# A change to a kernel

A Trainium2 kernel in raw Bass. Each change is traced through the code before it is run; then its result is given, and at the end why.

## The inputs

From the reference program:

~~~python
D_MODEL = 1024
BATCH = 1
SEQ = 512
DEPTH = 2
HEAD_DIM = 64
SWA_HEADS = 6
SWA_WIDTH = SWA_HEADS * HEAD_DIM
DILATED_BRANCHES = ((128, 1), (512, 4), (2048, 16))
SWA_BLOCK = 128
S5_CHANNELS = 256
S5_GROUP = 16
S5_GROUPS = S5_CHANNELS // S5_GROUP
S5_STATE = 64
S5_DT_MIN = 1e-3
S5_DT_MAX = 1e-1
MLA_HEADS = 6
MLA_NOPE = 64
MLA_ROPE = 32
MLA_QK = MLA_NOPE + MLA_ROPE
MLA_V = 64
MLA_WIDTH = MLA_HEADS * MLA_V
MLA_Q_LORA = 256
MLA_KV_LORA = 128
ROPE_THETA = 10000.0
ATTN_BLOCK = 128
D_MIX = SWA_WIDTH + S5_CHANNELS + MLA_WIDTH
IN_SPLITS = (SWA_WIDTH, SWA_WIDTH, SWA_WIDTH, S5_CHANNELS, MLA_Q_LORA, MLA_KV_LORA, MLA_ROPE)
IN_COLS = 3 * SWA_WIDTH + S5_CHANNELS + MLA_Q_LORA + MLA_KV_LORA + MLA_ROPE
T5_BUCKETS = 32
T5_MAX_DISTANCE = 2048
PEER_KEYS = 128
PEER_EXPERTS = PEER_KEYS * PEER_KEYS
PEER_HEADS = 8
PEER_TOPK = 16
PEER_DKEY = 256
PEER_BLOCK = 128
EPS = 1e-6
kernel_name = "hybrid_swa_s5_mla_peer_trunk"
~~~

The reference program's inputs, by name, type and shape:

~~~text
x: float32 [1, 512, 1024]
c: float32 [1, 1024]
w_in: float32 [2, 1024, 1824]
w_out: float32 [2, 1024, 1024]
mix_gain: float32 [2, 1024]
norm1_gain: float32 [2, 1024]
norm2_gain: float32 [2, 1024]
w_ada: float32 [2, 1024, 6144]
b_ada: float32 [2, 6144]
rel_bias: float32 [6, 32]
swa_q_gain: float32 [2, 64]
swa_k_gain: float32 [2, 64]
mla_q_lora_gain: float32 [2, 256]
mla_kv_lora_gain: float32 [2, 128]
w_uq: float32 [2, 256, 576]
w_ukv: float32 [2, 128, 768]
mla_q_gain: float32 [2, 96]
mla_k_gain: float32 [2, 96]
s5_a_re: float32 [2, 16, 64]
s5_a_im: float32 [2, 16, 64]
s5_b_re: float32 [2, 16, 64, 16]
s5_b_im: float32 [2, 16, 64, 16]
s5_c_re: float32 [2, 16, 16, 64]
s5_c_im: float32 [2, 16, 16, 64]
s5_d: float32 [2, 256]
s5_log_dt: float32 [2, 16]
w_glu: float32 [2, 256, 256]
b_glu: float32 [2, 256]
peer_wq: float32 [2, 1024, 2048]
peer_subkeys: float32 [2, 8, 2, 128, 128]
peer_u: float32 [2, 16384, 1024]
peer_v: float32 [2, 16384, 1024]
~~~

## The kernel

This version passes the check below. Parts that the changes do not touch are left out, as marked.

~~~python
import math
from contextlib import ExitStack
import numpy as np
import concourse.bass as bass
from concourse import mybir
ALU = mybir.AluOpType
ACT = mybir.ActivationFunctionType
AX = mybir.AxisListType
F32 = mybir.dt.float32
I32 = mybir.dt.int32
U32 = mybir.dt.uint32
P = 128
D = 1024
KD = D // P
S = 512
T = S // P
DEPTH = 2
TILES = DEPTH * T
# ... lines 19 to 21 left out
S5C = 256
GROUPS = 16
STATE = 64
GC = 16
SJ = GROUPS * STATE // P
NOPE = 64
ROPE = 32
HALFR = ROPE // 2
QK = NOPE + ROPE
QLORA = 256
KVLORA = 128
KEYS = 128
EXPERTS = KEYS * KEYS
# ... lines 35 to 40 stand in the diff
DIAGS = 4
HALF = P // 2
EPS = 1e-6
BUCKETS = 32
MAXDIST = 2048
BRANCHES = ((128, 1), (512, 4), (2048, 16))
NEG = -1e30
LOWEST = -3e38
HIGHEST = 3e38
GELU_S = math.sqrt(0.044715)
GELU_T = math.sqrt(2.0 / math.pi)
ROUND = 1.5 * 2.0 ** 23
ROUND13 = 1.5 * 2.0 ** 10
# ... lines 54 to 57 left out
WIDE = 256
CHUNK = KD * WIDE
ADA_W = CHUNK + WIDE
# ... lines 61 to 68 left out
def constants():
# ... lines 70 to 73 left out
    mult = sum(((dist >= 0) & (dist % dil == 0) & (dist <= window)).astype(np.float32)
               for window, dil in BRANCHES)
# ... lines 76 to 93 left out
    pack[:, CP_LIST:CP_LIST + TOPK] = np.arange(TOPK)
# ... lines 95 to 105 left out
        ins.then_inc(sem, 1)
        return n
    def __call__(self, ins, sem=None):
        n = self.mark(ins, sem)
        self.eng.wait_ge(sem or self.own, n)
class Feed:
    def __init__(self, work):
        self.work = work
        self.due = next(work, None)
    def upto(self, step):
        while self.due is not None and self.due <= step:
            self.due = next(self.work, None)
ADA_IN = {0: (0, 1, 2, 4, 3), 1: (5,), T - 1: (0, 1), T: (2, 4, 3), T + 1: (5,)}
# ... lines 119 to 134 stand in the diff
    order = []
    for j in range(TILES):
        ada = [("ada", l, 4 * r + c) for l, r in ada_rows(j) for c in range(4)]
        wi = [("wi", j, i) for i in range(8)]
        if j == 0:
            order += ada[:8] + wi[:1] + ada[8:12] + wi[1:5] + ada[12:13] + wi[5:7] + ada[13:14] + wi[7:] + ada[14:16]
            order += [("glu", j, 0), ("uk", j, 0)] + ada[16:]
        else:
            order += wi + ada + [("glu", j, 0), ("uk", j, 0)]
        order += [("wo", j, i) for i in range(4)] + [("wq", j, i) for i in range(8)]
    return order
def build(nc, a, out):
    outer = ExitStack()
    with outer:
# ... lines 149 to 151 left out
        def place(name, shape, dt=F32, offset=None):
            nonlocal top
            size = -(-4 * math.prod(shape[1:]) // 32) * 32
            if offset is None:
                offset = top
                top += size
            assert offset + size <= CEILING, (name, offset, size)
            return nc.alloc_sbuf_tensor_at(name, shape, dt, offset=offset)
# ... lines 160 to 181 left out
        ADP = place("ADP", [P, WIDE])
        IDX = place("IDX", [P, 2, SLOTS], U32)
        GATE = place("GATE", [P, 2, SLOTS])
        G1C = place("G1C", [P, DEPTH, KD])
        MODC = place("MODC", [P, 2, 2, KD])
        MAG = place("MAG", [P, DEPTH, SJ])
        CAR = place("CAR", [P, 2, SJ])
        V0 = place("V0", [P, 24])
        RS = place("RS", [P, 24])
        NT = place("NT", [P, 24])
        VN = place("VN", [P, 2])
        RN = place("RN", [P, 2])
        NMX = place("NMX", [P, 4])
# ... lines 195 to 201 stand in the diff
        base = top
        ZB = [place(f"ZB{i}", [P, 4, P], offset=base + 2048 * i) for i in range(7)]
        YT, SQ5, G5, YB = (place(s, [P, 2, P], offset=base + 1024 * i) for i, s in enumerate(("YT", "SQ5", "G5", "YB")))
        PB = place("PB", [P, 2, S], offset=base)
        PT = place("PT", [P, 2, S], offset=base + 4096)
        BM = place("BM", [P, 2, S], offset=base + 8192)
        QTS = place("QTS", [P, 3, P], offset=base + 12288)
        SQ = place("SQ", [P, D], offset=base + 14336)
        QTM = place("QTM", [QK, HEADS, P], offset=base + 14336)
        CT = place("CT", [P, 3, P], offset=base + 18432)
        QM = place("QM", [P, HEADS, QK], offset=base + 19968)
        KC = place("KC", [P, HEADS, QK], offset=base + 22272)
        UT = place("UT", [P, 2, P], offset=base + 24576)
        PRJ = place("PRJ", [P, 1184], offset=base + 25600)
        R7 = place("R7", [P, 7, ROPE], offset=base + 30336)
        HM = place("HM", [P, D], offset=base + 31232)
        KR = place("KR", [P, 1, ROPE], offset=base + 35328)
        BRI = place("BRI", [P, 2, SJ, 32], offset=base + 18432)
        BBS = place("BBS", [P, 2, SJ, 32], offset=base + 20480)
        BT = place("BT", [P, SJ, 32], offset=base + 22528)
        S5P = place("S5P", [P, 3, SJ], offset=base + 36608)
        STP = place("STP", [P, P], offset=base + 35456)
        K5 = place("K5", [P, 20, SJ], offset=base + 35968)
        SC = place("SC", [P, 2 * PH, KEYS], offset=base)
        T1 = place("T1", [P, 2 * PH, TOPK], offset=base + 8192)
        I1 = place("I1", [P, 2 * PH, TOPK], U32, offset=base + 9216)
# ... lines 228 to 238 stand in the diff
        sel = nc.alloc_sbuf_tensor_at("sel", [BUCKETS + 2, HEADS + 1], F32, offset=FLOOR + 2560)
        flip = nc.alloc_sbuf_tensor_at("flip", [P, P], F32, offset=FLOOR + 2592)
        wr = nc.alloc_sbuf_tensor_at("wr", [HEADS + 1, TOEP], F32, offset=FLOOR + 3136)
        ccol = nc.alloc_sbuf_tensor_at("ccol", [P, 3, KD], F32, offset=FLOOR + 5696)
        BMr = nc.alloc_sbuf_tensor_at("BMr", [P, HEADS + 1, S], F32, offset=FLOOR + 8192)
        WF = nc.alloc_sbuf_tensor_at("WF", [P, FIRST, ADA_W], F32, offset=FLOOR + 24576)
        PS = outer.enter_context(nc.psum_tensor("PS", [P, 8, 512], F32))
        toep = nc.dram_tensor("toep", (HEADS + 1, TOEP), F32, kind="Internal").ap()
        bmd = nc.dram_tensor("bmd", (HEADS + 1, P, S), F32, kind="Internal").ap()
        xmid = nc.dram_tensor("xmid", (TILES, P, D), F32, kind="Internal").ap()
        xend = nc.dram_tensor("xend", (T, P, D), F32, kind="Internal").ap()
        dve_step, act_step, route_step = sem("dve_step"), sem("act_step"), sem("route_step")
        consts, bias_in, lp_in, s5b_in, gb_in = (sem(s) for s in ("consts", "bias_in", "lp_in", "s5b_in", "gb_in"))
# ... lines 252 to 258 left out
        w_done = sem("w_done")
# ... lines 260 to 263 left out
        u_ev, bu_mm, rotated, prod, y_mm, s5_y, s5_sq, s5_z, s5_th, s5_g, s5_gate, s5_yb = (
            sem(f"s5_{s}") for s in ("u_ev", "bu_mm", "rotated", "prod", "y_mm", "y", "sq", "z", "th", "g", "gate", "yb"))
# ... lines 266 to 272 left out
        q_mm, q_ev, s_ev, s_mm = sem("q_mm"), sem("q_ev"), sem("s_ev"), sem("s_mm")
        g_in, g_exp, idx_done = sem("g_in"), sem("g_exp"), sem("idx_done")
# ... lines 275 to 277 left out
        number = {c: n for n, c in enumerate(order)}
        ada_number = {c: m for m, c in enumerate(x for x in order if x[0] == "ada")}
        first = number[("wi", 1, 0)]
        slot, turn, before, held = [], [], [], {}
        for n in range(len(order)):
            b = n % (2 + FIRST) if n < first else n % 2
            before.append(held.get(b))
            held[b] = n
            slot.append(b)
            turn.append(16 * slot.count(b))
# ... lines 288 to 291 left out
        def sp_program(sp):
            stores = {"xm": 0, "xf": 0}
            def chunk(c):
                kind, j, i = c
                n = number[c]
                if before[n] is not None:
                    sp.wait_ge(w_done, before[n] + 1)
# ... lines 299 to 310 left out
                if kind == "wq":
                    m = PH * j + i
                    if m >= 2:
                        sp.wait_ge(s_mm, m - 1)
                    sp.dma_start(SKT[:, m % 2, :], a["p_sk"][l, :, i * WIDE:(i + 1) * WIDE]).then_inc(sk_in[m % 2], 16)
# ... lines 316 to 352 left out
            for j in range(TILES):
                l, t = divmod(j, T)
                mine = order[number[("wi", j, 0)]:number[("wo", j, 2)]]
                if j == 0:
                    mine = order[6:number[("wo", 0, 2)]]
                for c in mine:
# ... lines 359 to 383 left out
                chunk(("wq", j, 0))
                chunk(("wq", j, 1))
                sp.wait_ge(n2_h, j + 1)
                sp.dma_start(xmid[j], XM[:, :]).then_inc(xm_out, 16)
                for i in range(2, 8):
                    chunk(("wq", j, i))
                if j >= 1:
                    load_f(j - 1)
                if j + 1 < TILES:
                    sp.wait_ge(xm_out, 16 * (j + 1))
                    if j + 1 < T:
                        src = a["x"][0, (j + 1) * P:(j + 2) * P, :]
                    else:
                        sp.wait_ge(xf_out, 16 * (j + 2 - T))
                        src = xend[j + 1 - T]
                    sp.dma_start(XM[:, :], src).then_inc(xm_in, 16)
            store_f(TILES - 2)
            load_f(TILES - 1)
            store_f(TILES - 1)
            sp.wait_ge(xf_out, 16 * TILES)
        def pool_program(pool):
# ... lines 405 to 412 stand in the diff
                if n >= RING:
                    pool.wait_ge(summed, n - RING + 1)
                pool.indirect_dma_start(
                    out=ring[n % RING], out_offset=None, in_=table,
                    in_offset=bass.IndirectOffsetOnAxis(ap=IDX[:, k % 2, s:s + 1], axis=0)).then_inc(ring_in[n % RING], 16)
        def pe_program(pe):
            def ada(chunks, step, bank=4):
                def combine(c):
                    m, r = ada_number[c], c[2] // 4
                    pe.wait_ge(ad_ev, m + 1)
                    if m >= 1:
                        pe.wait_ge(ad_out, m)
                    if r < 2:
# ... lines 426 to 428 left out
                    else:
                        last = pe.matmul(PS[:, bank + 1, 0:WIDE], SEL, ADP[:, :], start=True, stop=True)
                    last.then_inc(ad_mm, 1)
                for i, c in enumerate(chunks):
                    yield step + i // 2
                    n, m = number[c], ada_number[c]
# ... lines 435 to 437 left out
                    for k in range(KD + 1):
                        g = 32 * (k % 4)
                        last = pe.matmul(PS[g:g + 32, bank, 0:WIDE], CBC[:, k, :], weights(n)[:, k * WIDE:(k + 1) * WIDE],
                                         start=(k < 4), stop=(k >= 5), skip_group_check=True)
                    last.then_inc(w_done, 1)
# ... lines 443 to 450 left out
            def tile(j):
                l, t = divmod(j, T)
                kcols = slice(t * P, (t + 1) * P)
                yield at(j, 2)
                pe.wait_ge(n1_h, j + 1)
                pe.wait_ge(q_ev, PH * j) if j else pe.wait_ge(ad_out, 8)
# ... lines 457 to 461 left out
                n = number[("wi", j, 0)]
                pe.wait_ge(w_in[slot[n]], turn[n])
                pe.wait_ge(n1_ev, KD * (j + 1))
                for h in range(2):
                    for k in range(KD):
                        last = pe.matmul(PS[:, 4, h * P:(h + 1) * P],
                                         weights(n)[:, k * WIDE + h * P:k * WIDE + (h + 1) * P], HT[:, k, :],
                                         start=(k == 0), stop=(k == KD - 1))
                last.then_inc(w_done, 1)
# ... lines 471 to 477 left out
                if j >= 1:
                    pe.wait_ge(s_ev, PH * j)
                for h in range(2):
                    for c in range(2):
                        for q in range(4):
                            r = slice(32 * q, 32 * q + 32)
# ... lines 484 to 491 left out
                for i in range(1, 8):
                    yield at(j, 6 + i)
                    n, w = number[("wi", j, i)], PIECES[i][1]
# ... lines 495 to 502 left out
                    last.then_inc(w_done, 1)
# ... lines 504 to 519 left out
                if more:
                    pe.wait_ge(wi_ev, 7 * (j + 1))
                    yield from ada(more, at(j, 13))
# ... lines 523 to 538 left out
                n = number[("glu", j, 0)]
# ... lines 540 to 545 left out
                last.then_inc(w_done, 1)
                yield at(j, 16)
                n = number[("uk", j, 0)]
# ... lines 549 to 560 left out
                last.then_inc(w_done, 1)
# ... lines 562 to 573 left out
                for i, src in enumerate((QM, KC)):
# ... lines 575 to 578 left out
                def logits(i):
# ... lines 580 to 582 left out
                    if i < HEADS:
                        r = slice(i % 2 * HD, i % 2 * HD + HD)
# ... lines 585 to 629 left out
                for i in range(4):
                    yield at(j, 36 + i)
                    n = number[("wo", j, i)]
# ... lines 633 to 639 left out
                    for k in range(KD):
                        last = pe.matmul(PS[:, 6 + i % 2, 0:WIDE], HT[:, k, :], weights(n)[:, k * WIDE:(k + 1) * WIDE],
                                         start=(k == 0), stop=(k == KD - 1))
                    last.then_inc(w_done, 1)
# ... lines 644 to 650 left out
                def score(i):
                    m = PH * j + i
                    pe.wait_ge(q_ev, m + 1)
                    pe.wait_ge(sk_in[m % 2], 16 * (m // 2 + 1))
                    pe.wait_ge(s_ev, m - 1) if i >= 2 else pe.wait_ge(wo_res, 4 * (j + 1))
                    for h in range(2):
                        last = pe.matmul(PS[:, 6 + i % 2, h * P:(h + 1) * P], QP[:, i % 2, h * P:(h + 1) * P],
                                         SKT[:, m % 2, h * P:(h + 1) * P], start=True, stop=True)
                    last.then_inc(s_mm, 1)
                for i in range(PH):
                    yield at(j, 42 + 1.5 * i)
                    m, n = PH * j + i, number[("wq", j, i)]
                    pe.wait_ge(w_in[slot[n]], turn[n])
                    pe.wait_ge(q_ev, m - 1) if i >= 2 else pe.wait_ge(n2_ev, 2 * (j + 1))
                    for h in range(2):
                        for k in range(KD):
                            last = pe.matmul(PS[:, 4 + i % 2, h * P:(h + 1) * P],
                                             weights(n)[:, k * WIDE + h * P:k * WIDE + (h + 1) * P], HT[:, k, :],
                                             start=(k == 0), stop=(k == KD - 1))
                    last.then_inc(w_done, 1)
                    if i >= 1:
                        score(i - 1)
                yield at(j, 42 + 1.5 * PH)
                score(PH - 1)
# ... lines 675 to 682 left out
            def background():
# ... lines 684 to 690 left out
                yield from ada([("ada", 0, i) for i in range(8)], at(0, 0))
                for j in range(TILES):
                    yield from tile(j)
            def pair(k, i):
                m = PAIRS * k + i
# ... lines 696 to 700 left out
                for c in range(2):
                    for q in range(2):
                        row = ring[(n + q) % RING]
                        for r in range(2):
                            half = (r + q) % 2 * HALF
                            mm = pe.matmul(PS[half:half + HALF, 2 * c + r, :],
                                           DIAG[r * HALF:(r + 1) * HALF, (n + q) % DIAGS, :],
                                           row[r * HALF:(r + 1) * HALF, D + c * 512:D + (c + 1) * 512],
                                           start=(i == 0), stop=(i == PAIRS - 1), skip_group_check=True)
                        if c == 1:
                            mm.then_inc(summed, 1)
            def fold_sides(k):
                pe.wait_ge(sides_a, k + 1)
                pe.wait_ge(sides_d, k + 1)
                pe.wait_ge(s_ev, PH * min(k + 2, TILES))
# ... lines 716 to 722 left out
            for k in range(TILES):
                feed.upto(PHASE[k] - 1)
                for i in range(PAIRS):
# ... lines 726 to 729 left out
            fold_sides(TILES - 1)
        def act_program(act):
            link = Link(act, act_step)
            def ada_ev(chunks, step, bank=4):
                for i, c in enumerate(chunks):
                    yield step + i // 2
                    m, l, r, at_ = ada_number[c], c[1], c[2] // 4, c[2] % 4
                    act.wait_ge(w_done, number[c] + 1)
                    if m >= 1:
                        act.wait_ge(ad_mm, m)
                    act.activation(ADP[:, :], PS[:, bank, 0:WIDE], ACT.Copy).then_inc(ad_ev, 1)
# ... lines 741 to 743 left out
                    if r < 2:
                        act.activation(MODC[:, l, r, 2 * at_:2 * at_ + 2], PS[:, bank + 1, 0:4:2], ACT.Copy).then_inc(ad_out, 1)
                    else:
                        act.activation(MOD[:, (2, 4, 3, 5).index(r), at_ * WIDE:(at_ + 1) * WIDE], PS[:, bank + 1, 0:WIDE],
                                       ACT.Copy).then_inc(ad_out, 1)
            def setup(l):
                dt, tmp, w, sn, s2 = (K5[:, i, :] for i in range(5))
                act.wait_ge(s5b_in, 64 * (l + 1))
                act.activation(dt, S5P[:, 2, :], ACT.Exp).then_inc(k_act, 1)
                yield "rates"
                act.wait_ge(k_dve, 3 * l + 1)
                act.activation(MAG[:, l, :], tmp, ACT.Exp).then_inc(k_act, 1)
                act.wait_ge(k_dve, 3 * l + 2)
                act.activation(sn, w, ACT.Sin, scale=TWO_PI).then_inc(k_act, 1)
                act.activation(s2, w, ACT.Sin, scale=TWO_PI / 2).then_inc(k_act, 1)
                yield "turns"
                act.wait_ge(tab_f, l + 1)
                link(act.activation(CS[:, :, :], SN[:, :, :], ACT.Sin, scale=TWO_PI / 2))
                act.activation(SN[:, :, :], SN[:, :, :], ACT.Sin, scale=TWO_PI).then_inc(tab, 1)
# ... lines 763 to 770 stand in the diff
                    act.wait_ge(bw_tp, 2 * l + h + 1)
                    act.activation(BW[:, :, h, :], PS[:, 6 + h, 0:2 * P], ACT.Copy).then_inc(bw_ev, 1)
            def head(j, step):
                l = j // T
                if step == 0:
                    act.wait_ge(xm_in, 16 * (j + 1))
                    if j:
                        act.wait_ge(mx_tp, 2 * j)
                    act.activation(HM[:, :], XM[:, :], ACT.Square, accum_out=VN[:, 0:1]).then_inc(n1_ss, 1)
                elif step == 1:
                    act.wait_ge(n1_rs, j + 1)
                    act.activation(HM[:, :], XM[:, :], ACT.Copy, scale=RN[:, 0:1]).then_inc(n1_h, 1)
                elif step == 2:
                    if j:
                        act.wait_ge(w_done, number[("wq", j - 1, 7)] + 1)
                    act.wait_ge(modc, l + 1)
                    for k in range(KD):
                        if k % 4 == 0:
                            act.wait_ge(n1_tp, 2 * j + k // 4 + 1)
                        act.activation(HT[:, k, :], PS[:, 4 + k // 4, k % 4 * P:(k % 4 + 1) * P], ACT.Identity,
                                       scale=MODC[:, l, 1, k:k + 1], bias=MODC[:, l, 0, k:k + 1]).then_inc(n1_ev, 1)
                elif step == 3:
                    act.wait_ge(w_done, number[("wi", j, 0)] + 1)
                    if j >= 2:
                        act.wait_ge(folded, j - 1)
                    act.activation(UT[:, :, :].rearrange("p h n -> p (h n)"), PS[:, 4, 0:WIDE], ACT.Copy).then_inc(u_ev, 1)
            def tile(j):
# ... lines 798 to 813 stand in the diff
                    bw_evac(0)
                    side = ada_ev([("ada", 0, 4 * r + c) for r in (2, 4, 3) for c in range(4)], 0, 0)
                    next(side)
                    for _ in range(4):
                        next(side)
                for i in range(1, 8):
                    yield at(j, 6 + i)
                    w = PIECES[i][1]
                    act.wait_ge(w_done, number[("wi", j, i)] + 1)
                    if i == 1:
                        dst = PRJ[:, 768:1024]
                    elif i == 2:
                        dst = PRJ[:, 1024:1184]
                    elif i < 6:
                        dst = PRJ[:, (i - 3) * WIDE:(i - 2) * WIDE]
                    else:
                        dst = VS[:, t, (i - 6) * 192:(i - 5) * 192]
                    act.activation(dst, PS[:, 4 + i % 2, 0:w], ACT.Copy).then_inc(wi_ev, 1)
# ... lines 832 to 849 left out
                if more:
                    yield from ada_ev(more, at(j, 13))
# ... lines 852 to 855 left out
                for c, lo, hi in ((12, 768, 1024), (13, 1024, 1152)):
                    act.activation(PRJ[:, lo:hi], PRJ[:, lo:hi], ACT.Copy, scale=RS[:, c:c + 1]).then_inc(cn, 1)
                yield at(j, 14)
                act.wait_ge(cq_tp, j + 1)
                for i in range(3):
                    act.activation(CT[:, i, :], PS[:, 4, i * P:(i + 1) * P], ACT.Copy,
# ... lines 862 to 864 left out
                act.activation(QTS[:, :, :].rearrange("p h n -> p (h n)"), PS[:, 5, 0:384], ACT.Copy,
                               scale=LQ[:, 0:1]).then_inc(swa_ev, 1)
                act.wait_ge(swa_tp, 2 * j + 2)
                act.activation(KTS[:, :, kcols], PS[:, 6, 0:384].rearrange("p (h n) -> p h n", n=P), ACT.Copy,
                               scale=LP[:, LP_SK:LP_SK + 1]).then_inc(swa_ev, 1)
                act.wait_ge(w_done, number[("glu", j, 0)] + 1)
# ... lines 871 to 875 left out
                act.wait_ge(w_done, number[("uk", j, 0)] + 1)
                act.activation(VM[:, t, :], PS[:, 7, 0:384], ACT.Copy).then_inc(v_ev, 1)
# ... lines 878 to 881 left out
                act.activation(HM[:, SWA:SWA + S5C], PS[:, 7, 0:WIDE], ACT.Copy, scale=0.25).then_inc(yb_ev, 1)
# ... lines 883 to 887 left out
                act.activation(QTM[:, :, :].rearrange("p (b h) n -> p b (h n)", b=2), PS[0:QK, 4:6, 0:384], ACT.Copy,
                               scale=LQ[0:QK, 1:2]).then_inc(mla_ev, 1)
                act.wait_ge(mla_tp, 2 * j + 2)
                for b in range(2):
                    ev = act.activation(KTM[:, 3 * b:3 * b + 3, kcols],
                                        PS[0:QK, 6 + b, 0:384].rearrange("p (h n) -> p h n", n=P), ACT.Copy,
# ... lines 894 to 896 left out
                def evac(i):
# ... lines 898 to 901 left out
                    act.activation(PT[:, i % 2, 0:width], PS[:, 6, 0:width], ACT.Copy).then_inc(pev, 1)
# ... lines 903 to 919 left out
                for c, lo, hi in ((0, 0, SWA), (1, SWA, SWA + S5C), (2, SWA + S5C, D)):
                    act.activation(HM[:, lo:hi], HM[:, lo:hi], ACT.Copy, scale=RS[:, c:c + 1]).then_inc(mx_n, 1)
# ... lines 922 to 927 left out
                for k in range(KD):
                    if k % 4 == 0:
                        act.wait_ge(mx_tp, 2 * j + k // 4 + 1)
                    act.activation(HT[:, k, :], PS[:, 4 + k // 4, k % 4 * P:(k % 4 + 1) * P], ACT.Copy,
                                   scale=LP[:, LP_MIX + k:LP_MIX + k + 1]).then_inc(mx_ev, 1)
                yield at(j, 39)
                act.wait_ge(wo_res, 4 * (j + 1))
                act.activation(SQ[:, :], XM[:, :], ACT.Square, accum_out=VN[:, 1:2]).then_inc(n2_ss, 1)
                yield at(j, 41)
                for b in range(2):
                    act.wait_ge(n2_tp, 2 * j + b + 1)
                    act.activation(HT[:, 4 * b:4 * b + 4, :].rearrange("p k n -> p (k n)"), PS[:, 4 + b, :],
                                   ACT.Copy).then_inc(n2_ev, 1)
                def score_ev(i):
# ... lines 942 to 959 stand in the diff
                act.activation(ccol[:, 1, :], ccol[:, 0, :], ACT.Exp, scale=-1.0).then_inc(exp_c, 1)
                tables = setup(0)
                next(tables)
                head(0, 0)
                next(tables)
                next(tables, None)
                head(0, 1)
# ... lines 967 to 974 stand in the diff
                act.wait_ge(dotted, 2 * m + 2)
                act.activation(SQY[:, b, :], Y[:, b, :], ACT.Square, scale=GELU_S / GELU_T).then_inc(squared, 1)
                act.wait_ge(squared, m + 1)
                for q in range(2):
                    th = link.mark(act.activation(TH[:, b, q:q + 1], SQY[:, b, q:q + 1], ACT.Tanh,
                                                  scale=Y[:, b, q:q + 1], bias=Y[:, b, q:q + 1]))
                act.wait_ge(gated, m + 1)
                act.wait_ge(act_step, th)
                for q in range(2):
                    w = link.mark(act.activation(W[:, b, q:q + 1], TH[:, b, q:q + 1], ACT.Identity,
                                                 scale=G[:, b, q:q + 1], bias=G[:, b, q:q + 1]))
                act.wait_ge(act_step, w)
                for q in range(2):
# ... lines 988 to 990 left out
                    act.activation(DIAG[:, n % DIAGS, :], fold[:, :], ACT.Copy, scale=W[:, b, q:q + 1])\
                        .then_inc(diag_in, 1)
            def sides(k):
                act.wait_ge(summed, SLOTS * (k + 1))
                act.activation(SIDES[:, 0, :, :], PS[:, 0:2, :], ACT.Copy).then_inc(sides_a, 1)
            feed = Feed(background())
            feed.upto(-1)
            for k in range(TILES):
                feed.upto(PHASE[k] - 1)
                for i in range(PAIRS):
                    pair(k, i)
                    if k > 0 and i == 0:
                        sides(k - 1)
                    feed.upto(PHASE[k] + i)
# ... lines 1005 to 1011 stand in the diff
                link(dve.tensor_scalar(y.bitcast(I32), t.bitcast(I32), -1.0, float(0x5F3759DF), ALU.mult, ALU.add))
                for i in range(3):
                    link(dve.tensor_tensor(t, y, y, ALU.mult))
                    link(dve.scalar_tensor_tensor(t, t, -0.5, v, ALU.mult, ALU.mult))
                    last = dve.scalar_tensor_tensor(y, t, 1.5, y, ALU.add, ALU.mult)
                    if i < 2:
                        link(last)
                return last
            def once():
                dve.wait_ge(consts, 48)
                dve.wait_ge(exp_c, 1)
                link(dve.tensor_scalar(ccol[:, 1, :], ccol[:, 1, :], 1.0, None, ALU.add))
                link(dve.reciprocal(ccol[:, 2, :], ccol[:, 1, :]))
                link(dve.tensor_tensor(ccol[:, 0, :], ccol[:, 0, :], ccol[:, 2, :], ALU.mult))
                link(dve.tensor_copy(CBC[:, 0:KD, :], ccol[:, 0, :].unsqueeze(2).to_broadcast([P, KD, 32])))
                dve.tensor_copy(CBC[:, KD, :], CPK[:, CP_E0:CP_E0 + 1].to_broadcast([P, 32])).then_inc(cbc_in, 1)
# ... lines 1028 to 1040 left out
            def ada(chunks, step, bank=4):
                for i, c in enumerate(chunks):
                    m, l, r, at_ = ada_number[c], c[1], c[2] // 4, c[2] % 4
                    if r == 4:
                        yield step + i // 2
                        row = MOD[:, 1, at_ * WIDE:(at_ + 1) * WIDE]
                        dve.wait_ge(gb_in, 16 * (l + 1))
                        dve.wait_ge(ad_mm, m + 1)
                        link(dve.scalar_tensor_tensor(row, PS[:, bank + 1, 0:WIDE], 1.0, row, ALU.add, ALU.mult), ad_out)
                    else:
                        link.count["ad_out"] = m + 1
                    if (r, at_) == (1, 3):
                        yield step + i // 2
# ... lines 1054 to 1062 left out
            def setup(l):
# ... lines 1064 to 1077 left out
                stp = STP[:, :].unsqueeze(1).to_broadcast([P, SJ, P])
                link(dve.tensor_tensor(SN[:, :, :], stp, whi.unsqueeze(2).to_broadcast([P, SJ, P]), ALU.mult))
                link(dve.tensor_scalar(CS[:, :, :], SN[:, :, :], ROUND, ROUND, ALU.add, ALU.subtract))
                link(dve.tensor_tensor(SN[:, :, :], SN[:, :, :], CS[:, :, :], ALU.subtract))
                yield "phase"
                link(dve.tensor_tensor(CS[:, :, :], stp, wlo.unsqueeze(2).to_broadcast([P, SJ, P]), ALU.mult))
# ... lines 1084 to 1107 left out
                crb = cr.unsqueeze(2).to_broadcast([P, SJ, 32])
                cib = ci.unsqueeze(2).to_broadcast([P, SJ, 32])
# ... lines 1110 to 1121 left out
            def tile(j):
# ... lines 1123 to 1147 left out
                for h in range(2):
# ... lines 1149 to 1151 left out
                    for o, z, part in ((zr, z0, 0), (zi, z1, 1)):
                        for q in range(4):
                            jj = 4 * h + q
                            first = CAR[:, part, jj:jj + 1] if t else 0.0
                            done = link.mark(dve.tensor_tensor_scan(
                                o[:, q, :], MAG[:, l, jj:jj + 1].to_broadcast([P, P]), z[:, q, :], first, ALU.mult, ALU.add))
# ... lines 1158 to 1187 left out
                if more:
                    yield from ada(more, at(j, 13))
# ... lines 1190 to 1199 left out
                dve.tensor_tensor(x, x, RS[:, 0:12].unsqueeze(2).to_broadcast([P, 12, HD]), ALU.mult).then_inc(swa_n, 1)
# ... lines 1201 to 1216 left out
                link.mark(dve.tensor_tensor(QM[:, :, 0:NOPE], PS[:, 4, 0:384].rearrange("p (h c) -> p h c", c=NOPE),
                                            RS[:, 0:6].unsqueeze(2).to_broadcast([P, HEADS, NOPE]), ALU.mult))
                link.mark(dve.tensor_tensor(R7[:, 0:6, :], PS[:, 5, 0:192].rearrange("p (h c) -> p h c", c=ROPE),
                                            RS[:, 6:12].unsqueeze(2).to_broadcast([P, HEADS, ROPE]), ALU.mult))
                link(dve.tensor_tensor(KC[:, :, 0:NOPE], PS[:, 6, 0:384].rearrange("p (h c) -> p h c", c=NOPE),
                                       RS[:, 12:18].unsqueeze(2).to_broadcast([P, HEADS, NOPE]), ALU.mult))
# ... lines 1223 to 1226 left out
                cb, sb_ = (CPK[:, o + t * HALFR:o + (t + 1) * HALFR].unsqueeze(1).to_broadcast([P, 7, HALFR])
# ... lines 1228 to 1237 left out
                dve.tensor_copy(KC[:, :, NOPE:QK], KR[:, :, :].to_broadcast([P, HEADS, ROPE])).then_inc(mla_n, 1)
                width = (t + 1) * P
                def finish(g):
# ... lines 1241 to 1245 left out
                    dve.tensor_tensor(HM[:, y0:y0 + SWA].rearrange("p (h c) -> p h c", c=HD),
                                      PS[:, 7, 0:384].rearrange("p (h c) -> p h c", c=HD),
                                      RDN[:, 6 * g:6 * g + 6].unsqueeze(2).to_broadcast([P, HEADS, HD]),
# ... lines 1249 to 1272 left out
                for i in range(4):
                    yield at(j, 36 + i)
                    cols = slice(i * WIDE, (i + 1) * WIDE)
                    dve.wait_ge(w_done, number[("wo", j, i)] + 1)
# ... lines 1277 to 1279 left out
                    res = HM[:, cols]
                    link(dve.tensor_tensor(res, PS[:, 6 + i % 2, 0:WIDE], MOD[:, 0, cols], ALU.mult))
                    dve.tensor_tensor(XM[:, cols], XM[:, cols], res, ALU.add).then_inc(wo_res, 1)
                yield at(j, 40)
                h2 = H2[:, j % 2, :]
                dve.wait_ge(n2_ss, j + 1)
                link(dve.tensor_scalar(VN[:, 1:2], VN[:, 1:2], 1.0 / D, EPS, ALU.mult, ALU.add))
                link(rsqrt(VN[:, 1:2], RN[:, 1:2], 1))
                dve.wait_ge(ad_out, ada_done(l, 3))
                dve.wait_ge(wo_res, 4 * (j + 1))
                link(dve.scalar_tensor_tensor(h2, XM[:, :], RN[:, 1:2], MOD[:, 1, :], ALU.mult, ALU.mult))
                dve.tensor_tensor(h2, h2, MOD[:, 2, :], ALU.add).then_inc(n2_h, 1)
                yield from route(j)
# ... lines 1293 to 1299 stand in the diff
                    ins.then_inc(route_step, 1)
                early = j + 1 < TILES
                def next_norm():
                    nonlocal early
                    if early and now >= at(j + 1, 1):
                        early = False
                        norm1(j + 1)
                def top16(values, tops, places):
                    for half in range(2):
                        part = slice(8 * half, 8 * half + 8)
                        step(dve.max(tops[:, part], values))
                        dve.wait_ge(route_step, routed)
                        step(dve.max_index(places[:, part], tops[:, part], values))
                        if half == 0:
# ... lines 1314 to 1366 stand in the diff
                    for side in range(2):
                        top16(SC[:, 2 * h + side, :], T1[:, 2 * h + side, :], I1[:, 2 * h + side, :])
                        now += 0.65
                        yield now
                        next_norm()
                    dve.wait_ge(route_step, routed)
                    step(dve.tensor_tensor(CA[:, :, :], T1[:, 2 * h, :].unsqueeze(2).to_broadcast([P, TOPK, TOPK]),
# ... lines 1374 to 1384 stand in the diff
                    next_norm()
            def background():
                yield at(0, 0)
                once()
                yield from ada([("ada", 0, i) for i in range(8)], at(0, 0))
                for j in range(TILES):
                    yield from tile(j)
# ... lines 1392 to 1397 stand in the diff
                    row = ring[n % RING][:, 0:D]
                    dve.scalar_tensor_tensor(row, row, GELU_T, H2[:, k % 2, :], ALU.mult, ALU.mult,
                                             accum_out=Y[:, b, q:q + 1]).then_inc(dotted, 1)
                dve.wait_ge(dotted, 2 * m + 2)
                dve.tensor_tensor(G[:, b, :], Y[:, b, :], GATE[:, k % 2, 2 * i:2 * i + 2], ALU.mult).then_inc(gated, 1)
            def sides(k):
                dve.wait_ge(summed, SLOTS * (k + 1))
                dve.tensor_copy(SIDES[:, 1, :, :], PS[:, 2:4, :]).then_inc(sides_d, 1)
            def finish(k):
                dve.wait_ge(folded, k + 1)
                dve.wait_ge(xf_in, 16 * (k + 1))
                dve.wait_ge(ad_out, ada_done(k // T, 5))
                sums = PS[:, 6:8, :]
# ... lines 1411 to 1415 left out
            for k in range(TILES):
                feed.upto(PHASE[k] - 1)
                for i in range(PAIRS):
# ... lines 1419 to 1424 left out
            sides(TILES - 1)
            finish(TILES - 1)
# ... lines 1427 to 1442 left out
def kernel(**inputs):
    import numpy as _np
    import concourse.bacc as _bacc
    from concourse import mybir as _mybir
    from concourse.bass_utils import run_bass_kernel_spmd as _run
# ... lines 1448 to 1454 left out
    laid["p_wo"] = _np.concatenate([rows(v["w_out"][:, :, i * WIDE:(i + 1) * WIDE], WIDE) for i in range(4)], axis=2)
    laid["p_wq"] = _np.concatenate([rows(v["peer_wq"][:, :, i * WIDE:(i + 1) * WIDE], WIDE) for i in range(8)], axis=2)
    laid["p_sk"] = v["peer_subkeys"].transpose(0, 4, 1, 2, 3).reshape(DEPTH, P, PH * 2 * KEYS)
# ... lines 1458 to 1462 left out
    ada = [_np.concatenate([rows(v["w_ada"][:, :, i * WIDE:(i + 1) * WIDE], WIDE),
                            _np.broadcast_to(v["b_ada"][:, None, i * WIDE:(i + 1) * WIDE], (DEPTH, P, WIDE))], axis=2)
# ... lines 1465 to 1494 left out
    laid["p_uv"] = _np.concatenate([v["peer_u"], v["peer_v"]], axis=-1).reshape(DEPTH * EXPERTS, 2 * D)
# ... lines 1496 to 1505 left out
~~~

## The check

Each version is built for the chip and then run in the instruction-level simulator with its race detector on. The run must end, and the outputs must be finite and agree with the reference within bounds. A version can fail by a data race, a semaphore race, a deadlock, NaN or inf, wrong values, a read of memory that it has not written, or a refusal by the build. The simulator fills memory that was never written with NaN and refuses most reads of bytes that still belong to an earlier tile.

## Change 1, to the kernel above

~~~diff
--- before.py
+++ after.py
@@ -35,6 +35,9 @@
 PH = 8
 TOPK = 16
 SLOTS = PH * TOPK
+BATCH = 2
+BATCHES = PH // BATCH
+LOT = SLOTS // BATCHES
 PAIRS = SLOTS // 2
 RING = 8
 FIRST = 4
@@ -119,16 +122,27 @@
 def shift(j):
     return 2 * len(ADA_IN.get(j, ())) if j > 0 else 0
 def clocks():
-    start, phase = [-PAIRS], [0]
+    start, phase = [-LEAD], [0]
     for j in range(1, TILES + 1):
         start.append(max(phase[j - 1], start[j - 1] + shift(j - 1) + TAIL - 3))
         phase.append(max(phase[j - 1] + PAIRS, start[j] + shift(j) + READY) if j < TILES else None)
     return start, phase
-READY = 56
+LEAD = 58
+READY = 54
 TAIL = 65
 START, PHASE = clocks()
 def at(j, step):
     return START[j] + step + (shift(j) if step >= 14 else 0)
+def route_clock(j):
+    heads, batches, now = [], [], at(j, 43)
+    for h in range(PH):
+        now = max(now, at(j, 43.5 + 1.5 * h))
+        heads.append(now)
+        now += 2.0
+        if h % BATCH == BATCH - 1:
+            batches.append(now)
+            now += 1.4
+    return heads, batches
 def ada_rows(j):
     return [(0 if j < T - 1 else 1, r) for r in ADA_IN.get(j, ())]
 def chunk_order():
@@ -195,7 +209,7 @@
         DEN = place("DEN", [P, 2 * HEADS])
         RDN = place("RDN", [P, 2 * HEADS])
         Y, SQY, TH, G, W = (place(f"v_{s}", [P, 4, 2]) for s in ("y", "sq", "th", "g", "w"))
-        SU = place("SU", [P, PH // 2])
+        SU = place("SU", [P, BATCH])
         eye = CPK[:, CP_EYE:CP_EYE + P]
         SEL = CPK[:, CP_SEL:CP_SEL + P]
         ring = [ringbuf[:, b, :] for b in range(RING)]
@@ -228,11 +242,11 @@
         I1f = place("I1f", [P, 2 * PH, TOPK], offset=base + 10240)
         B1 = place("B1", [P, PH, TOPK], offset=base + 11264)
         BC = place("BC", [P, PH, TOPK], U32, offset=base + 11776)
-        EQ = place("EQ", [P, SLOTS // 2, TOPK], offset=base + 12288)
+        EQ = place("EQ", [P, LOT, TOPK], offset=base + 12288)
         CA = place("CA", [P, TOPK, TOPK], offset=base + 16384)
-        B2 = place("B2", [P, 2, SLOTS // 2], U32, offset=base + 17408)
-        B2f = place("B2f", [P, 2, SLOTS // 2], offset=base + 17920)
-        EX = place("EX", [P, 2, SLOTS // 2], offset=base + 18432)
+        B2 = place("B2", [P, 2, LOT], U32, offset=base + 17408)
+        B2f = place("B2f", [P, 2, LOT], offset=base + 17920)
+        EX = place("EX", [P, 2, LOT], offset=base + 18432)
         QP = place("QP", [P, 2, WIDE], offset=base + 18944)
         SIDES = place("SIDES", [P, 2, 2, S], offset=base + 18944)
         rows = nc.alloc_sbuf_tensor_at("rows", [BUCKETS + 2, TOEP], F32, offset=FLOOR + 0)
@@ -405,8 +419,8 @@
             table = a["p_uv"]
             for n in range(TILES * SLOTS):
                 k, s = divmod(n, SLOTS)
-                if s % (SLOTS // 2) == 0:
-                    pool.wait_ge(idx_done, 2 * k + 1 + s // (SLOTS // 2))
+                if s % LOT == 0:
+                    pool.wait_ge(idx_done, BATCHES * k + 1 + s // LOT)
                 if n == 0:
                     pool.wait_ge(w_done, first)
                     pool.wait_ge(bmd_in, 16)
@@ -763,8 +777,8 @@
                 link(act.activation(CS[:, :, :], CS[:, :, :], ACT.Square, scale=math.sqrt(2.0)))
                 act.activation(CS[:, :, :], CS[:, :, :], ACT.Copy, scale=-1.0, bias=1.0).then_inc(tab, 1)
             def gates(j, g):
-                act.wait_ge(g_in, 2 * j + g + 1)
-                gate = GATE[:, j % 2, g * SLOTS // 2:(g + 1) * SLOTS // 2]
+                act.wait_ge(g_in, BATCHES * j + g + 1)
+                gate = GATE[:, j % 2, g * LOT:(g + 1) * LOT]
                 act.activation(gate, gate, ACT.Exp).then_inc(g_exp, 1)
             def bw_evac(l):
                 for h in range(2):
@@ -798,16 +812,17 @@
                 l, t = divmod(j, T)
                 kcols = slice(t * P, (t + 1) * P)
                 owed = j > 0
+                last = route_clock(j - 1)[1][-1] + 0.5 if j else None
                 for step in range(2 if j == 0 else 0, 4):
-                    if owed and at(j - 1, TAIL - 1) <= at(j, step):
+                    if owed and last <= at(j, step):
                         owed = False
-                        yield at(j - 1, TAIL - 1)
-                        gates(j - 1, 1)
+                        yield last
+                        gates(j - 1, BATCHES - 1)
                     yield at(j, step)
                     head(j, step)
                 if owed:
-                    yield at(j - 1, TAIL - 1)
-                    gates(j - 1, 1)
+                    yield last
+                    gates(j - 1, BATCHES - 1)
                 side = None
                 if j == 0:
                     yield at(j, 4)
@@ -942,18 +957,23 @@
                     act.wait_ge(s_mm, PH * j + i + 1)
                     act.activation(SC[:, 2 * i:2 * i + 2, :].rearrange("p h n -> p (h n)"), PS[:, 6 + i % 2, 0:WIDE],
                                    ACT.Copy).then_inc(s_ev, 1)
-                for i in range(PH):
+                due = [(b + 0.5, g) for g, b in enumerate(route_clock(j)[1][:-1])]
+                for i in range(PH + 1):
+                    while due and due[0][0] <= at(j, 42 + 1.5 * i):
+                        b, g = due.pop(0)
+                        yield b
+                        gates(j, g)
                     yield at(j, 42 + 1.5 * i)
-                    act.wait_ge(w_done, number[("wq", j, i)] + 1)
-                    if i >= 2:
-                        act.wait_ge(s_mm, PH * j + i - 1)
-                    act.activation(QP[:, i % 2, :], PS[:, 4 + i % 2, 0:WIDE], ACT.Copy).then_inc(q_ev, 1)
+                    if i < PH:
+                        act.wait_ge(w_done, number[("wq", j, i)] + 1)
+                        if i >= 2:
+                            act.wait_ge(s_mm, PH * j + i - 1)
+                        act.activation(QP[:, i % 2, :], PS[:, 4 + i % 2, 0:WIDE], ACT.Copy).then_inc(q_ev, 1)
                     if i >= 1:
                         score_ev(i - 1)
-                yield at(j, 42 + 1.5 * PH)
-                score_ev(PH - 1)
-                yield at(j, READY - 3)
-                gates(j, 0)
+                for b, g in due:
+                    yield b
+                    gates(j, g)
             def background():
                 yield at(0, 0)
                 act.wait_ge(consts, 48)
@@ -967,8 +987,8 @@
                 yield from ada_ev([("ada", 0, i) for i in range(8)], at(0, 0))
                 for j in range(TILES):
                     yield from tile(j)
-                yield at(TILES - 1, TAIL - 1)
-                gates(TILES - 1, 1)
+                yield route_clock(TILES - 1)[1][-1] + 0.5
+                gates(TILES - 1, BATCHES - 1)
             def pair(k, i):
                 m = PAIRS * k + i
                 b = m % 4
@@ -1005,7 +1025,7 @@
             sides(TILES - 1)
         def dve_program(dve):
             link = Link(dve, dve_step)
-            routed = 0
+            routed = batched = 0
             def rsqrt(v, y, n):
                 t = NT[:, 0:n]
                 link(dve.tensor_scalar(t.bitcast(I32), v.bitcast(I32), 1, None, ALU.logical_shift_right))
@@ -1293,7 +1313,8 @@
             def route(j):
                 nonlocal routed
                 l = j // T
-                now = at(j, 43)
+                heads, batches = route_clock(j)
+                now = heads[0]
                 def step(ins):
                     nonlocal routed
                     routed += 1
@@ -1314,53 +1335,50 @@
                             dve.wait_ge(route_step, routed)
                             step(dve.match_replace(values, tops[:, part], values, LOWEST))
                             dve.wait_ge(route_step, routed)
-                def group(g):
-                    nonlocal now
-                    heads = slice(4 * g, 4 * g + 4)
-                    gate = GATE[:, j % 2, g * SLOTS // 2:(g + 1) * SLOTS // 2].rearrange("p (h s) -> p h s", s=TOPK)
+                def batch(g):
+                    nonlocal now, batched
+                    mine = slice(BATCH * g, BATCH * (g + 1))
+                    gate = GATE[:, j % 2, g * LOT:(g + 1) * LOT].rearrange("p (h s) -> p h s", s=TOPK)
                     dve.wait_ge(route_step, routed)
-                    dve.tensor_tensor(gate, B1[:, heads, :], B1[:, heads, 0:1].to_broadcast([P, 4, TOPK]),
+                    dve.tensor_tensor(gate, B1[:, mine, :], B1[:, mine, 0:1].to_broadcast([P, BATCH, TOPK]),
                                       ALU.subtract).then_inc(g_in, 1)
-                    bc = BC[:, heads, :].rearrange("p h s -> p (h s)")
-                    step(dve.tensor_copy(I1f[:, 8 * g:8 * g + 8, :], I1[:, 8 * g:8 * g + 8, :]))
+                    bc = BC[:, mine, :].rearrange("p h s -> p (h s)")
+                    both = slice(2 * BATCH * g, 2 * BATCH * (g + 1))
+                    step(dve.tensor_copy(I1f[:, both, :], I1[:, both, :]))
                     step(dve.tensor_scalar(B2[:, 0, :], bc, 4, None, ALU.logical_shift_right))
                     step(dve.tensor_scalar(B2[:, 1, :], bc, 15, None, ALU.bitwise_and))
                     dve.wait_ge(route_step, routed)
                     step(dve.tensor_copy(B2f[:, :, :], B2[:, :, :]))
-                    yield now
-                    next_norm()
-                    i4 = I1f[:, 8 * g:8 * g + 8, :].rearrange("p (h j) k -> p h j k", j=2)
-                    eq4 = EQ[:, :, :].rearrange("p (h s) k -> p h s k", h=4)
+                    i4 = I1f[:, both, :].rearrange("p (h j) k -> p h j k", j=2)
+                    eq4 = EQ[:, :, :].rearrange("p (h s) k -> p h s k", h=BATCH)
                     lst = CPK[:, CP_LIST:CP_LIST + TOPK]
                     for i in range(2):
-                        now += 1.3
+                        now += 0.7
                         yield now
                         next_norm()
                         dve.wait_ge(route_step, routed)
-                        step(dve.tensor_tensor(EQ[:, :, :], B2f[:, i, :].unsqueeze(2).to_broadcast([P, SLOTS // 2, TOPK]),
-                                               lst.unsqueeze(1).to_broadcast([P, SLOTS // 2, TOPK]), ALU.is_equal))
+                        step(dve.tensor_tensor(EQ[:, :, :], B2f[:, i, :].unsqueeze(2).to_broadcast([P, LOT, TOPK]),
+                                               lst.unsqueeze(1).to_broadcast([P, LOT, TOPK]), ALU.is_equal))
                         dve.wait_ge(route_step, routed)
-                        step(dve.tensor_tensor(eq4, eq4, i4[:, :, i, :].unsqueeze(2).to_broadcast([P, 4, TOPK, TOPK]),
+                        step(dve.tensor_tensor(eq4, eq4, i4[:, :, i, :].unsqueeze(2).to_broadcast([P, BATCH, TOPK, TOPK]),
                                                ALU.mult))
                         dve.wait_ge(route_step, routed)
                         step(dve.tensor_reduce(EX[:, i, :], EQ[:, :, :], AX.X, ALU.add))
                     dve.wait_ge(route_step, routed)
                     step(dve.scalar_tensor_tensor(EX[:, 0, :], EX[:, 0, :], float(KEYS), EX[:, 1, :], ALU.mult, ALU.add))
                     dve.wait_ge(route_step, routed)
-                    dve.tensor_scalar(IDX[:, j % 2, g * SLOTS // 2:(g + 1) * SLOTS // 2], EX[:, 0, :],
-                                      float(l * EXPERTS), None, ALU.add).then_inc(idx_done, 1)
-                    now = max(now, at(j, READY - 2 if g == 0 else TAIL))
-                    yield now
-                    next_norm()
-                    dve.wait_ge(g_exp, 2 * j + g + 1)
+                    dve.tensor_scalar(IDX[:, j % 2, g * LOT:(g + 1) * LOT], EX[:, 0, :], float(l * EXPERTS), None,
+                                      ALU.add).then_inc(idx_done, 1)
+                    dve.wait_ge(g_exp, BATCHES * j + g + 1)
                     step(dve.tensor_reduce(SU[:, :], gate, AX.X, ALU.add))
                     dve.wait_ge(route_step, routed)
                     step(dve.reciprocal(SU[:, :], SU[:, :]))
                     dve.wait_ge(route_step, routed)
                     step(dve.scalar_tensor_tensor(gate, gate, 0.5 / GELU_T,
-                                                  SU[:, :].unsqueeze(2).to_broadcast([P, 4, TOPK]), ALU.mult, ALU.mult))
+                                                  SU[:, :].unsqueeze(2).to_broadcast([P, BATCH, TOPK]), ALU.mult, ALU.mult))
+                    batched += 1
                 for h in range(PH):
-                    now = max(now, at(j, 43.5 + 1.5 * h))
+                    now = heads[h]
                     yield now
                     next_norm()
                     dve.wait_ge(s_ev, PH * j + h + 1)
@@ -1374,11 +1392,11 @@
                                            T1[:, 2 * h + 1, :].unsqueeze(1).to_broadcast([P, TOPK, TOPK]), ALU.add))
                     dve.wait_ge(route_step, routed)
                     top16(CA[:, :, :].rearrange("p a b -> p (a b)"), B1[:, h, :], BC[:, h, :])
-                    now += 0.7
-                    if h == 3:
-                        yield from group(0)
-                    if h == PH - 1:
-                        yield from group(1)
+                    if h % BATCH == BATCH - 1:
+                        now = batches[h // BATCH]
+                        yield now
+                        next_norm()
+                        yield from batch(h // BATCH)
                 if early:
                     now = max(now, at(j + 1, 1))
                     yield now
@@ -1392,6 +1410,7 @@
             def pair(k, i):
                 m = PAIRS * k + i
                 b = m % 4
+                assert batched > (2 * m + 1) // LOT
                 for q in range(2):
                     n = 2 * m + q
                     dve.wait_ge(ring_in[n % RING], 16 * (n // RING + 1))
~~~

### Trace

1. Hunks in order.
- Constants: BATCH=2, BATCHES=4, LOT=32 (SLOTS=128, PAIRS=64).
- Clocks: `start` begins at -LEAD=-58, READY goes from 56 to 54, and `route_clock` is new.
- SU shrinks to [P,2].
- EQ, B2, B2f and EX shrink to LOT, with offsets unchanged.
- Pool waits idx_done once per 32 slots.
- ACT `gates` counts g_in by BATCHES; ACT tile places the last gate from `route_clock`.
- ACT score loop: gates 0 and 1 are interleaved, gate 2 follows the loop, and the last score_ev becomes trip i=8.
- ACT end: the final gate moves.
- DVE: `batched` is new, `group` becomes `batch`, and the g_exp wait follows idx_done with no yield between. `pair` gains an assert.

2. Space and shapes. EX ends at base+18432+256, below QP at 18944. EQ is 32*16*4=2048 bytes, ending at 14336. For g=3, `both` is 12:16 of 16 and `mine` is 6:8. SU [P,2] broadcasts over [P,2,16]. The views agree, and every region shrinks or keeps its size.

3. Semaphore counts. Each tile makes 4 increments of g_in, g_exp and idx_done. Pool at slot s=96 of tile k waits 4k+4, met by batch 3. ACT gate g waits 4j+g+1, and DVE waits g_exp 4j+g+1. These agree on the first and last trips.

4. Does the immediate g_exp wait deadlock DVE against ACT? Relative to START+shift, the heads run at 43.5, 45.5, 48.9, 50.9, 54.3, 56.3, 59.7, 61.7 and the batches at 47.5, 52.9, 58.3, 63.7. Each batch's last yield is 1.4 later. Gates stand at 48.0, 53.4, 58.8, 64.2. Gate 0 comes before trip i=4; `score_ev(0)` and `score_ev(1)` were issued at i=1 and i=2, so heads 0 and 1 can run. DVE reaches its wait at 48.9, after ACT's 48.0. Gate 3 may follow head steps 0 to 2, of which 1 and 2 need norm1; `next_norm()` issues it by 63.7, ahead of DVE's wait at 65.1. No cycle here.

5. Is GATE or IDX overwritten or used too early? The halves alternate by j % 2 as before. For k=0, the batches end at -9.1, -3.7, 1.7 and 7.1. `assert batched > (2 * m + 1) // LOT` needs 1, 2, 3 and 4 batches at pairs 0, 16, 32 and 48. All four hold, so the build does not stop on the assert.

6. What does READY=54 do to the score loop? Its last event is `at(j, 54)`, and `feed.upto(PHASE[k] - 1)` runs before the phase's first pair. Taking shift as 2 per ADA_IN entry with T=4:
- j=1: start 4, phase max(64, 4+2+54)=64; at 54 is 60.
- j=2: start 68, phase 128; at 54 is 122.
- j=3: start 130, phase 192; at 54 is 188.
- j=4: start max(192, 130+4+62)=196, phase max(256, 196+6+54)=256; at 54 is 256.
- j=5: start 264, phase max(320, 264+2+54)=320; at 54 is 320.
- j=6: start 328, phase 384; at 54 is 382. j=7: start 390, phase 448; at 54 is 444.
So at j=4 and j=5 the last score falls exactly on PHASE, outside `feed.upto(PHASE[k] - 1)`. With the old constants start[4] is 194 and phase[4] is 256, so step 54 stood at 254, inside the feed.

7. Follow ACT at k=4. `feed.upto(255)` ends with trip i=7 (254.5): QP[:,1] is filled for head 7 and score_ev(6) runs. Then come `pair(4, 0)` and `sides(3)`, and only then `feed.upto(256)` with gate 1 (255.4) and `score_ev(7)`. `sides` writes SIDES[:,0], bytes base+18944 to 23039. QP occupies base+18944 to 20991, with head 7 in the upper half. Before the change, `score_ev(7)` and its `act.wait_ge(s_mm, ...)` stood ahead of `sides` and protected QP. Now `sides` waits only `summed` >= 512.

8. Follow PE. `yield at(j, 42 + 1.5 * PH)` with `score(PH - 1)` is also at 256, so PE cannot issue it in `feed.upto(255)`. The loop body for phase 4 is left out. PE's pair 0 restarts banks 0 to 3, which `sides(3)` reads, so a wait on that copy has to stand ahead of it; its lines are not printed. Taking PE's loop to have ACT's form (pair, then feed), score(7) comes after the SIDES write and multiplies SIDES data as if it were QP. Its own waits, `q_ev`, `sk_in` and `s_ev`, do not prevent that.

9. A stronger consequence concerns `fold_sides(3)`. Ahead of its matmuls it has `pe.wait_ge(s_ev, PH * min(k + 2, TILES))`, that is 40: all eight score evacuations of tile 4. The eighth needs `s_mm` from score(7). If the fold is issued in PE's phase 4 at i=0, the trip on which ACT runs `sides`, it stands ahead of `feed.upto(256)`. PE then waits for s_ev 40, ACT's `score_ev(7)` waits for s_mm 40, and that increment stands behind PE's wait. The fold's trip number is among the left-out lines. At i=0 this is a hang; at a later trip the order survives and step 8 gives wrong scores.

10. Can anything else supply s_ev 40? Only `score_ev` increments s_ev, eight times per tile, and each waits its own s_mm. The Trainium skill's hang page lists an unsatisfiable set of semaphore waits as a first cause of a kernel-level hang. No other engine can free PE.

11. Remaining places. EX's shrinkage leaves QP alone. DVE's half of SIDES starts at base+23040, above QP. The final gate stands at `route_clock(7)` 64.2, before DVE's last batch wait at 65.1. Nothing more is found.

12. Weighing. The route batches themselves close. The fault is the tie of score 7 with PHASE at tiles 4 and 5. It removes the s_mm wait that kept SIDES off QP, and it puts the last score behind anything PE issues at trip 0. The forecast is a hang at phase 4 in `fold_sides`' wait on s_ev, taking the fold to sit at trip 0 as `sides` does. The runner-up is wrong values, if the fold sits later. An unordered race is less likely, since the bank hand-over should order the SIDES write before score(7).

Verdict before the run: it deadlocks (chance of passing: 6 in 100).

### Result

The version failed with a data race.

~~~text
RaceCondition: Single-core race (core 0)
WRITE(SIDES_135) without proper synchronization with prior op READ(QP_134) which is PE instruction #4622, but this WRITE is only synchronized with PE instructions through #4620.
Prior Instruction I-10822 :  PE Matmult out=[dt.float32@PS_set+3712:[[4096, 128], [1, 128]]] in=[dt.float32@SKT_64_set+384:[[512, 128], [1, 128]], dt.float32@QP_134_set+384:[[512, 128], [1, 128]]] start_tensor_calc=True stop_tensor_calc=True tile_size=(128, 128) tile_position=(0, 0)  update:S[s_mm]++1
Current Instruction I-19780 : ACT Activation wait:S[v_summed]>=512 out=[dt.float32@SIDES_135_set:[[2048, 128], [1, 1024]]] in=[dt.float32@PS_set:[[4096, 128], [1, 1024]], 0, 1, 0] func=ActivationFunctionType.Copy  update:S[f_sides_a]++1
~~~

## Trying a fix

Steps 6 and 7 found this: PE #4622 is a head 7 score reading QP's upper half (`QP_134_set+384`), while `SIDES_135`'s write waits only `v_summed` >= 512, covering #4620. READY must exceed 54; 55 restores program order at tiles 4 and 5 alike.

~~~diff
--- before.py
+++ after.py
@@ -129,5 +129,5 @@
     return start, phase
 LEAD = 58
-READY = 54
+READY = 55
 TAIL = 65
 START, PHASE = clocks()
~~~

PHASE[4] becomes 257 and PHASE[5] 321, so steps at 256 and 320 run inside the feeds; `score_ev(7)` and its `s_mm` wait precede `sides`, and the fold's `s_ev` 40 is supplied first. Phases 6 and 7 move to 385 and 449; the starts stay. Tile 5 keeps 7 trips after phase 4, above tile 3's margin of 2. The batch assert still holds. The residual risk is the first batch-related race that this one hid. Chance of passing: 84 in 100.

The patched version passed the check.

By the clocks, the last scores of tiles 4 and 5 now stand ahead of `sides`, and the pass agrees with that; the patched version was not run on a chip. The patch cures the fault and keeps the batches. "READY must exceed 54" is too strong: an `s_mm` wait ahead of the copy in ACT's `sides` could also order it. Phases 4 to 7 each start one step later than in the failing version. The protection still rests on clock arithmetic.

## Why change 1 failed

The Trainium skill's "Trainium Architecture — The Big Picture" decides: engines run in parallel and only semaphores order them. In the first kernel start[4] was 194, so the last score fell at 254. ACT's `act.wait_ge(s_mm, PH * j + i + 1)`, with a count of 40, then came before `sides(3)`. The change moved that step to 256, which is PHASE[4], so the wait fell behind `sides(3)`, whose SIDES write covers QP. With no such wait ahead of the write, a chip could overwrite QP under a running matmul; not run.

The trace in hindsight. Steps 6 and 7 found the lost `s_mm` wait, and their numbers hold. Step 8 went wrong with "score(7) comes after the SIDES write". It gave PE ACT's loop form and chose one order. The message records the PE read as the prior operation. The printed waits, `act.wait_ge(summed, SLOTS * (k + 1))` on one side and `q_ev`, `sk_in`, `s_ev` on the other, order the two in neither direction, and the message shows that no left-out wait put the write behind the read.

Step 9 built a hang by assuming `fold_sides(3)` stands ahead of score(7). Score(7) already appears as a prior PE instruction in the message, so that order did not hold. Its other branch, "step 8 gives wrong scores", rests on the order that step 8 assumed and falls with it. In the patched version `score_ev(7)` stays at 256 but PHASE[4] is 257, so it runs before the phase and the suspected cycle is absent.

Step 12 dismissed the race because "the bank hand-over should order the SIDES write before score(7)". No printed line says so, and `sides` itself waits only on `summed`.

To carry over. When a change moves clock constants that place instructions on several engines, recompute each tile's last event against its phase start. If a wait for the last read of some bytes slips behind a write to them, test whether any remaining semaphore orders the pair before predicting a hang or wrong values.
